# A change to a kernel

A Trainium2 kernel in Tile for eight cores. Each change is traced through the code before it is run; then its result is given, and at the end why.

## The reference

~~~python
import jax, jax.numpy as jnp
from jax import lax
import numpy as np
D_MODEL = 1024
BATCH = 1
SEQ = 1024
DEPTH = 1
CHUNK = 64
MIX_WIDTH = D_MODEL
CONV_CH = MIX_WIDTH // 2
CONV_WIDTH = 31
CONV_GROUPS = 8
HGRN_WIDTH = MIX_WIDTH - CONV_CH
HGRN_HEADS = 4
HGRN_DK = HGRN_WIDTH // HGRN_HEADS
HGRN_DV = HGRN_WIDTH // HGRN_HEADS
IN_COLS = 2 * CONV_CH + 4 * HGRN_WIDTH
D_FF = 4 * D_MODEL
RMS_EPS = 1e-6
GN_EPS = 1e-5
kernel_name = "hymba_conformer_hgrn2_adaln_block"
def _rms(x, w):
    xf = x.astype(jnp.float32)
    y = xf * lax.rsqrt(jnp.mean(xf * xf, axis=-1, keepdims=True) + RMS_EPS)
    return (y * w.astype(jnp.float32)).astype(x.dtype)
def _conv_mixer(u_val, u_gate, w_dw, b_dw, gn_gain, gn_bias):
    B, S, _ = u_val.shape
    u = u_val * jax.nn.sigmoid(u_gate)
    y = lax.conv_general_dilated(
        u, w_dw[:, None, :].astype(u.dtype), window_strides=(1,),
        padding=[(CONV_WIDTH - 1, 0)],
        dimension_numbers=("NWC", "WIO", "NWC"),
        feature_group_count=CONV_CH) + b_dw
    yf = y.astype(jnp.float32).reshape(B, S, CONV_GROUPS, CONV_CH // CONV_GROUPS)
    mu = jnp.mean(yf, axis=-1, keepdims=True)
    var = jnp.mean(jnp.square(yf - mu), axis=-1, keepdims=True)
    yf = ((yf - mu) * lax.rsqrt(var + GN_EPS)).reshape(B, S, CONV_CH)
    yf = yf * gn_gain.astype(jnp.float32) + gn_bias.astype(jnp.float32)
    return jax.nn.silu(yf).astype(u_val.dtype)
def _hgrn2(q, fl, i, g, lb, g_out):
    B, S, _ = q.shape
    N = S // CHUNK
    f32 = jnp.float32
    qf = jax.nn.silu(q.astype(f32))
    f = lb + (1.0 - lb) * jax.nn.sigmoid(fl.astype(f32))
    logf = jnp.log(f)
    k = 1.0 - f
    v = i.astype(f32)
    def to_chunks(t, d):
        return t.reshape(B, N, CHUNK, HGRN_HEADS, d).transpose(1, 0, 3, 2, 4)
    qc, kc, lc = to_chunks(qf, HGRN_DK), to_chunks(k, HGRN_DK), to_chunks(logf, HGRN_DK)
    vc = to_chunks(v, HGRN_DV)
    causal = jnp.tril(jnp.ones((CHUNK, CHUNK), dtype=bool))
    def step(state, inp):
        qb, kb, vb, lb_ = inp
        cum = jnp.cumsum(lb_, axis=2)
        diff = cum[:, :, :, None, :] - cum[:, :, None, :, :]
        decay = jnp.exp(jnp.where(causal[None, None, :, :, None], diff, -jnp.inf))
        att = jnp.einsum("bhtk,bhsk,bhtsk->bhts", qb, kb, decay)
        o = jnp.einsum("bhts,bhsv->bhtv", att, vb) + \
            jnp.einsum("bhtk,bhkv->bhtv", qb * jnp.exp(cum), state)
        last = cum[:, :, -1:, :]
        state = jnp.exp(last[:, :, 0, :])[..., None] * state + \
            jnp.einsum("bhsk,bhsv->bhkv", kb * jnp.exp(last - cum), vb)
        return state, o
    s0 = jnp.zeros((B, HGRN_HEADS, HGRN_DK, HGRN_DV), f32)
    _, oc = lax.scan(step, s0, (qc, kc, vc, lc))
    o = oc.transpose(1, 0, 3, 2, 4).reshape(B, S, HGRN_HEADS, HGRN_DV)
    o = _rms(o, g_out.reshape(HGRN_HEADS, HGRN_DV))
    o = o * jax.nn.silu(g.astype(f32).reshape(B, S, HGRN_HEADS, HGRN_DV))
    return o.reshape(B, S, HGRN_WIDTH).astype(q.dtype)
def setup_float32(seed: int = 0) -> dict:
    key = jax.random.key(0)
    ks = jax.random.split(key, 20)
    nrm = jax.random.normal
    L, D = DEPTH, D_MODEL
    return {
        "x": nrm(ks[0], (BATCH, SEQ, D), jnp.float32),
        "c": nrm(ks[1], (BATCH, D), jnp.float32),
        "w_ada": nrm(ks[2], (L, D, 6 * D), jnp.float32) * D ** -0.5,
        "b_ada": nrm(ks[3], (L, 6 * D), jnp.float32) * 0.02,
        "lb_logits": nrm(ks[4], (L + 1, HGRN_WIDTH), jnp.float32) * 0.1,
        "g_pre_mix": 1.0 + 0.02 * nrm(ks[5], (L, D), jnp.float32),
        "w_in": nrm(ks[6], (L, D, IN_COLS), jnp.float32) * D ** -0.5,
        "b_in": nrm(ks[7], (L, IN_COLS), jnp.float32) * 0.02,
        "w_dw": nrm(ks[8], (L, CONV_WIDTH, CONV_CH), jnp.float32) * CONV_WIDTH ** -0.5,
        "b_dw": nrm(ks[9], (L, CONV_CH), jnp.float32) * 0.02,
        "gn_gain": 1.0 + 0.02 * nrm(ks[10], (L, CONV_CH), jnp.float32),
        "gn_bias": nrm(ks[11], (L, CONV_CH), jnp.float32) * 0.02,
        "g_hgrn_out": 1.0 + 0.02 * nrm(ks[12], (L, HGRN_WIDTH), jnp.float32),
        "w_out": nrm(ks[13], (L, MIX_WIDTH, D), jnp.float32) * MIX_WIDTH ** -0.5,
        "g_post_mix": 1.0 + 0.02 * nrm(ks[14], (L, D), jnp.float32),
        "g_pre_ffn": 1.0 + 0.02 * nrm(ks[15], (L, D), jnp.float32),
        "w_up": nrm(ks[16], (L, D, D_FF), jnp.float32) * D ** -0.5,
        "w_down": nrm(ks[17], (L, D_FF, D), jnp.float32) * D_FF ** -0.5,
        "g_post_ffn": 1.0 + 0.02 * nrm(ks[18], (L, D), jnp.float32),
    }
def reference_float32(x, c, w_ada, b_ada, lb_logits, g_pre_mix, w_in, b_in, w_dw, b_dw, gn_gain,
              gn_bias, g_hgrn_out, w_out, g_post_mix, g_pre_ffn, w_up, w_down, g_post_ffn):
    lb_all = jnp.cumsum(jax.nn.softmax(lb_logits.astype(jnp.float32), axis=0), axis=0)
    c_act = jax.nn.silu(c)
    for l in range(DEPTH):
        mod = c_act @ w_ada[l] + b_ada[l]
        sh_m, sc_m, gt_m, sh_f, sc_f, gt_f = [m[:, None, :] for m in jnp.split(mod, 6, axis=-1)]
        h = _rms(x, g_pre_mix[l]) * (1.0 + sc_m) + sh_m
        p = h @ w_in[l] + b_in[l]
        o0 = 2 * CONV_CH
        cv = _conv_mixer(p[..., :CONV_CH], p[..., CONV_CH:o0],
                         w_dw[l], b_dw[l], gn_gain[l], gn_bias[l])
        W = HGRN_WIDTH
        hg = _hgrn2(p[..., o0:o0 + W], p[..., o0 + W:o0 + 2 * W],
                    p[..., o0 + 2 * W:o0 + 3 * W], p[..., o0 + 3 * W:o0 + 4 * W],
                    lb_all[l], g_hgrn_out[l])
        y = jnp.concatenate([cv, hg], axis=-1) @ w_out[l]
        x = x + gt_m * _rms(y, g_post_mix[l])
        h = _rms(x, g_pre_ffn[l]) * (1.0 + sc_f) + sh_f
        y = jnp.square(jax.nn.relu(h @ w_up[l])) @ w_down[l]
        x = x + gt_f * _rms(y, g_post_ffn[l])
    return x
_first_inputs = setup_float32
def setup_float32(seed=0):
    import zlib
    import numpy as np
    out = dict(_first_inputs(seed))
    spreads = {}
    factors = {'lb_logits': 8.0,
     'g_pre_mix': 4.89,
     'b_in': 4.216,
     'b_dw': 53.928,
     'gn_gain': 200.0,
     'gn_bias': 200.0,
     'g_hgrn_out': 63.8,
     'g_post_mix': 43.292,
     'g_pre_ffn': 59.916,
     'g_post_ffn': 80.921}
    for name, (base, spread) in spreads.items():
        noise = np.random.default_rng([zlib.crc32(name.encode()), seed]).standard_normal(out[name].shape)
        drawn = base * np.exp(spread * noise) if base else spread * noise
        out[name] = __import__('jax').numpy.asarray(drawn.astype(out[name].dtype))
    for name, factor in factors.items():
        out[name] = (out[name] * factor).astype(out[name].dtype)
    return out
_narrow_inputs = setup_float32
def setup_float32(seed=0):
    out = dict(_narrow_inputs(seed))
    wider = {'gn_gain': 5.5, 'gn_bias': 5.96, 'g_hgrn_out': 3.39, 'g_pre_ffn': 3.09, 'g_post_ffn': 3.58}
    for name, times in wider.items():
        mean = out[name].mean()
        out[name] = (mean + times * (out[name] - mean)).astype(out[name].dtype)
    return out
_drawn_inputs = setup_float32
def setup_float32(seed=0):
    import zlib
    import numpy as np
    out = dict(_drawn_inputs(seed))
    spreads = {}
    factors = {}
    for name, (base, spread) in spreads.items():
        noise = np.random.default_rng([zlib.crc32(name.encode()), seed]).standard_normal(out[name].shape)
        drawn = base * np.exp(spread * noise) if base else spread * noise
        out[name] = __import__('jax').numpy.asarray(drawn.astype(out[name].dtype))
    for name, factor in factors.items():
        out[name] = (out[name] * factor).astype(out[name].dtype)
    return out
def setup_inputs():
    return {k: jnp.asarray(v).astype(jnp.bfloat16) for k, v in setup_float32(0).items()}
def reference(**inputs):
    out = reference_float32(**{k: v.astype(jnp.float32) for k, v in inputs.items()})
    return jax.tree.map(lambda v: v.astype(jnp.bfloat16), out)
~~~

## The kernel

This version passes the check below. Parts that the changes do not touch are left out, as marked.

~~~python
from contextlib import ExitStack
import numpy as np
import ml_dtypes
import concourse.tile as tile
import concourse.bass as bass
from concourse import mybir
from concourse.libnrt import PhysicalAddress, get_dma_mask_from_physical, logical_to_physical_core_id
from concourse.replica_groups import get_hbm_peer
A = mybir.ActivationFunctionType
OP = mybir.AluOpType
BF = mybir.dt.bfloat16
F32 = mybir.dt.float32
U16 = mybir.dt.uint16
I32 = mybir.dt.int32
ALL = [list(range(8))]
ENG = mybir.EngineType
T = 128
H = 32
W = T + H
# ... lines 20 to 24 left out
def kernel(tc, ins, outs):
# ... lines 26 to 38 left out
            rk[r, :, 9 + j] = 0.0 if j < r else -1e30
    rank_d = nc.inline_tensor(rk.reshape(1024, 17), name="k_rank")
    with (
# ... lines 42 to 48 stand in the diff
        def sb(name, shape, dt=F32, tag=None):
            return cp.tile(list(shape), dt, name=name, tag=tag or name)
        wada = ins["w_ada"][0]
# ... lines 52 to 59 left out
        def wload(dst, src, depth=2, after=None):
            d = nc.sync.dma_start(out=dst, in_=src)
            if after is not None:
# ... lines 63 to 72 left out
        xt = sb("xt", [128, 1024], BF)
        nc.sync.dma_start(out=xt[:], in_=ins["x"][0, bass.ds(pid * 128, 128), :])
        xh = sb("xh", [H, 1024], BF)
        nc.sync.dma_start(out=xh[:], in_=ins["x"][0, bass.ds((pid * 128 + 992) % 1024, H), :])
        COL = {"uv": 0, "ug": 512, "q": 1024, "fl": 1536, "i": 2048, "g": 2560}
        wt = {}
        def load_in(nm, after=None):
            t = wp.tile([128, 8, 512], BF, name="w_" + nm, tag="w")
            wload(t[:], win[:, :, COL[nm]:COL[nm] + 512], after=after)
            wt[nm] = t
        wt["ug"] = wp.tile([128, 8, 512], BF, name="w_ug", tag="w")
        wload(wt["ug"][:, :, 0:256], win[:, :, COL["ug"]:COL["ug"] + 256])
# ... lines 85 to 87 left out
        rkt = sb("rkt", [128, 17])
        nc.sync.dma_start(out=rkt[:], in_=rank_d[bass.ds(pid * 128, 128), :])
        def pload(name, items, eng):
            t = sb(name, [128, 128], BF)
            at, rows = 0, {}
            for nm, ap in items:
                n = ap.shape[0]
                eng.dma_start(out=t[at:at + n, :], in_=ap)
                rows[nm] = (at, at + n)
                at += n
            return t, rows, at
        def pr(nm):
            return ins[nm].rearrange("o (k p) -> (o k) p", p=128)
        pack1, rows1, np1 = pload("pack1", (("b_ada", pr("b_ada")), ("g_pre_mix", pr("g_pre_mix")),
                                            ("lb", pr("lb_logits"))), nc.scalar)
        brow = sb("brow", [1, 3584], BF)
        nc.gpsimd.dma_start(out=brow[0:1, 0:3072], in_=ins["b_in"][:, :])
        nc.gpsimd.dma_start(out=brow[0:1, 3072:3584], in_=ins["b_dw"][:, :])
        pack2, rows2, np2 = pload("pack2", tuple((nm, pr(nm)) for nm in (
            "g_pre_ffn", "g_post_mix", "g_post_ffn", "gn_gain", "gn_bias", "g_hgrn_out")), nc.gpsimd)
        ident = cst[:, 0:128]
        gmat = cst[:, 128:256]
        cmask = cst[:, 256:384].bitcast(U16)
        ones_row = sb("ones_row", [1, W], BF)
        nc.vector.memset(ones_row[:], 1.0)
        omat = sb("omat", [128, 128], BF)
        nc.vector.memset(omat[:], 1.0 / 128)
        onesm = sb("onesm", [128, 128], BF)
        nc.vector.memset(onesm[:], 1.0)
        eps6 = sb("eps6", [128, 1])
        nc.vector.memset(eps6[:], 1e-6)
# ... lines 119 to 132 stand in the diff
        ce = sb("ce", [128, 1])
        nc.scalar.activation(ce[:], cps[:], A.Exp, scale=-1.0)
        nc.vector.tensor_scalar(ce[:], ce[:], 1.0, None, op0=OP.add)
        nc.vector.reciprocal(ce[:], ce[:])
        csil = sb("csil", [128, 1], BF)
        nc.vector.tensor_tensor(csil[:], cps[:], ce[:], op=OP.mult)
        def matvec(w, n, name):
            mp = bank(name, [128, n])
            for f in range(n):
                nc.tensor.matmul(mp[:, f:f + 1], w[:, f * 128:(f + 1) * 128], csil[:], start=True, stop=True)
            ms = sb(name + "_s", [128, n])
            return ms, nc.vector.tensor_copy(ms[:], mp[:])
        m1, m1i = matvec(wa1, 16, "m1")
        mod1 = sb("mod1", [128, 8, 16])
        mod2 = sb("mod2", [128, 8, 32])
        sall = sb("sall", [128, 8, 260], I32)
        cc1 = ctx.enter_context(tc.collective(replica_groups=ALL, shared_outs=[mod1[:], mod2[:], sall[:]], sems=3))
        def gather(dst, src, i):
            cc1.remote_dma_broadcast_einops(dst[:], src[:], remote_sem=cc1.sems[i], repeat="R p f -> S p R f")
            cc1.wait_inc(cc1.sems[i], 16, acquire=[dst[:]])
        gather(mod1, m1, 0)
        wload(wt["ug"][:, :, 256:512], win[:, :, COL["ug"] + 256:COL["ug"] + 512], after=m1i)
        for nm in ("uv", "fl", "i", "q"):
            load_in(nm)
        wa2 = wp.tile([128, 4096], BF, name="wa2", tag="w")
        wload(wa2[:], wada[:, 2048:6144])
        ups, dns, wo = [], [], []
        def load_up(j):
            t = wp.tile([128, 8, 512], BF, name=f"up{j}", tag="w")
            wload(t[:], wup[:, :, j * 512:(j + 1) * 512])
            ups.append(t)
        def load_dn(j):
# ... lines 165 to 176 stand in the diff
            return par[nm] if i is None else par[nm][:, i:i + 1]
        unpack(pack1, rows1, np1)
        wdp = bank("wdp", [128, 4, 32], BF)
        for c in range(4):
            nc.tensor.transpose(wdp[:, c, 0:31], wdw[:, c * 128:(c + 1) * 128], ident[0:31, 0:31])
        wdT16 = sb("wdT16", [128, 4, 31], BF)
        nc.vector.tensor_copy(wdT16[:], wdp[:, :, 0:31])
        wd = sb("wd", [128, 4, 31, 128], BF)
        def build_wd(eng, c):
            for j0 in range(0, 31, 8):
                n = min(8, 31 - j0)
                if eng is nc.gpsimd:
                    eng.affine_select(out=wd[:, c, j0:j0 + n], in_=wdT16[:, c, j0:j0 + n, None].to_broadcast([128, n, 128]),
                                      compare_op=OP.is_equal, fill=0.0, base=0, pattern=[[0, n], [-1, 128]],
                                      channel_multiplier=1)
                else:
                    eng.tensor_tensor(wd[:, c, j0:j0 + n], ident[:, None, :].to_broadcast([128, n, 128]),
                                      wdT16[:, c, j0:j0 + n, None].to_broadcast([128, n, 128]), op=OP.mult)
        build_wd(nc.gpsimd, 0)
# ... lines 196 to 214 stand in the diff
        ssh = sb("ssh", [128, 1])
        nc.scalar.activation(junk[0:H], xh[:], A.Square, accum_out=ssh[0:H])
        rsh = rstd(ssh, H, 1.0 / 1024, eps6, "rsh")
        dgh = sb("dgh", [H, H], BF)
        nc.vector.tensor_scalar(dgh[:], ident[0:H, 0:H], rsh[0:H, 0:1], None, op0=OP.mult)
# ... lines 220 to 347 stand in the diff
        for c in range(2):
            t = wp.tile([128, 8, 512], BF, name=f"wo{c}", tag="w")
# ... lines 350 to 434 stand in the diff
                for i in range(NB):
                    t0 = c * 64 + 8 * i
# ... lines 437 to 447 stand in the diff
        nc.vector.tensor_tensor(mb[:], mod2v[:], P("b_ada")[:, 16:48], op=OP.add)
# ... lines 449 to 459 stand in the diff
                                    compare_op=OP.is_equal, fill=0.0, base=0, pattern=[[0, 8], [-1, 128]],
                                    channel_multiplier=1)
            return dg
        def gate_rows(dg, name, tag):
            out = sb(name, [128, 1024], F32, tag=tag)
            for c in range(2):
                gp = bank(f"{name}_p{c}")
                nc.tensor.matmul(gp[:], onesm[:], dg[:, 4 * c:4 * c + 4, :].rearrange("p k f -> p (k f)"),
                                 start=True, stop=True)
# ... lines 469 to 528 stand in the diff
        tail = sb("tail", [128, 2, 1024], F32, tag="kp8")
        tmp, x1 = tail[:, 0], tail[:, 1]
        half = [slice(0, 512), slice(512, 1024)]
        for c in range(2):
            nc.scalar.activation(junk[:, half[c]], y1[c][:], A.Square, accum_out=s2[:, c:c + 1])
            nc.vector.tensor_tensor(tmp[:, half[c]], y1[c][:], gtm[:, half[c]], op=OP.mult)
        nc.vector.tensor_tensor(s2[:, 0:1], s2[:, 0:1], s2[:, 1:2], op=OP.add)
        rm = rstd(s2[:, 0:1], 128, 1.0 / 1024, eps6, "rm")
        x1b = sb("x1b", [128, 1024], BF, tag="cum")
        for c in range(2):
            nc.vector.scalar_tensor_tensor(x1b[:, half[c]], tmp[:, half[c]], rm[:, 0:1], xt[:, half[c]],
                                           op0=OP.mult, op1=OP.add)
            nc.scalar.activation(junk[:, half[c]], x1b[:, half[c]], A.Square, accum_out=s2[:, 2 + c:3 + c])
        nc.vector.tensor_tensor(s2[:, 2:3], s2[:, 2:3], s2[:, 3:4], op=OP.add)
        rf = rstd(s2[:, 2:3], 128, 1.0 / 1024, eps6, "rf")
        dgf = sb("dgf", [128, 128], BF)
        nc.vector.tensor_scalar(dgf[:], ident, rf[:, 0:1], None, op0=OP.mult)
# ... lines 546 to 551 stand in the diff
                                    op0=OP.mult, op1=OP.add)
            h2i = nc.scalar.activation(h2[:, k + 4, :], hps[1][:, k, :], A.Identity, bias=bfv[:, k + 4:k + 5],
                                       scale=af[:, k + 4:k + 5])
        nc.gpsimd.tensor_tensor(x1, tmp, rm[:, 0:1].to_broadcast([128, 1024]), op=OP.mult)
        nc.gpsimd.tensor_tensor(x1, x1, xt[:], op=OP.add)
        h2p = sb("h2p", [128, 8, T], BF, tag="qe")
        yrecv = sb("yrecv", [128, 1024], BF, tag="dd")
        oall = sb("oall", [128, 2, 8, 512], BF, tag="wd")
# ... lines 560 to 563 left out
        def to_neighbour(dst, src, sem):
            for arm in tc.SwitchCoreId([ENG.Pool], n=128):
# ... lines 566 to 572 left out
        hids = sb("hids", [128, 2, 16, T], BF, tag="sall")
        hidO, hidP = hids[:, 0], hids[:, 1]
        def up(j, src, hid, name):
            p = bank(f"{name}{j}", [128, 4, T])
# ... lines 577 to 580 left out
            rl = cp.tile([128, 4, T], F32, name=f"rl{name}{j}", tag="kdif", bufs=3)
            nc.vector.tensor_scalar(rl[:], p[:], 0.0, None, op0=OP.max)
            nc.scalar.activation(hid[:, 4 * j:4 * j + 4, :], rl[:], A.Square)
# ... lines 584 to 586 left out
        gtf = gate_rows(dgt, "gtf", "wa1")
# ... lines 588 to 591 left out
        yp = [bank(f"yp{c}") for c in range(2)]
        ysend = sb("ysend", [128, 1024], BF, tag="d2")
        for c in range(2):
# ... lines 595 to 597 left out
            if c == 0:
                nc.scalar.activation(ysend[:, half[c]], yp[c][:], A.Copy)
# ... lines 600 to 602 left out
        y2 = [bank(f"y2{c}") for c in range(2)]
        tmp2 = sb("tmp2", [128, 1024], F32, tag="gtm")
        for c in range(2):
# ... lines 606 to 608 left out
            nc.tensor.matmul(y2[c][:], ident, yrecv[:, half[c]], start=False, stop=True)
# ... lines 610 to 633 left out
~~~

## The check

Each version is built for the chip and then run in the instruction-level simulator with its race detector on. The run must end, and the outputs must be finite and agree with the reference within bounds. A version can fail by a data race, a semaphore race, a deadlock, NaN or inf, wrong values, a read of memory that it has not written, or a refusal by the build. The simulator fills memory that was never written with NaN and refuses most reads of bytes that still belong to an earlier tile. Tile gives a tile its slot at its first write; tiles of one tag take their slots in the order in which the code first writes them, while other ready work may be reordered; a deadlock over slots is found when the kernel is built. The race detector takes semaphore waits and drains, with what follows from them, as order. Queue order serves between TensorE's matmuls and transposes, except in the row-tile case below; on another engine it does not order a compute instruction's write after an earlier compute instruction's read, whatever the distance. It also counts as data races, when nothing orders them, two engines on one PSUM bank and 32-partition quadrant, reads included; two matmuls from different row tiles of one tiling mode into one bank and quadrant; and two Pool instructions in which different Q7 cores both read or both write the same 16 partitions, the cores being counted from each operand's start partition. A wait on an engine's compute instruction covers its earlier compute instructions. Most reads of SBUF or PSUM bytes last written under another tensor's name are refused, padding included.

## Change 1, to the kernel above

~~~diff
--- before.py
+++ after.py
@@ -42,7 +42,7 @@
         tc.sbuf_pool(name="cst", bufs=1) as cp,
         tc.sbuf_pool(name="wring", bufs=10) as wp,
         tc.tile_pool(name="ps", bufs=8, space=bass.MemoryType.PSUM) as psp,
-        tc.manual_schedule(engines={ENG.PE}),
+        tc.manual_schedule(engines={ENG.PE, ENG.Activation, ENG.DVE, ENG.Pool}),
     ):
         def bank(name, shape=(128, 512), dt=F32):
             return psp.tile(list(shape), dt, name=name, tag="b")
@@ -119,14 +119,14 @@
         eps5 = sb("eps5", [128, 1])
         nc.vector.memset(eps5[:], 1e-5)
         rmask = sb("rmask", [128, 4, T])
-        nc.gpsimd.memset(rmask[:], 1.0)
-        nc.gpsimd.memset(rmask[:, :, 0:1], 0.0)
+        nc.vector.memset(rmask[:], 1.0)
+        nc.vector.memset(rmask[:, :, 0:1], 0.0)
         kp = sb("kp", [128, NB, 8, 64], BF, tag="kp8")
         nc.vector.memset(kp[:].rearrange("p i c t -> p (i c t)").bitcast(F32), 0.0)
         ones8 = sb("ones8", [128, 8])
         nc.vector.memset(ones8[:], 1.0)
         attS = sb("attS", [128, 4, T], BF)
-        nc.gpsimd.memset(attS[:], 0.0)
+        nc.vector.memset(attS[:], 0.0)
         ctx = ExitStack()
         cps = bank("cps", [128, 1])
         nc.tensor.matmul(cps[:], crow[0:1, :], ones_row[0:1, 0:1], start=True, stop=True)
@@ -165,12 +165,25 @@
             t = wp.tile([128, 4, 1024], BF, name=f"dn{j}", tag="w")
             wload(t[:], wdn[j])
             dns.append(t)
+        def rstd(ssq, n, inv, eps, name):
+            t = sb(name, [128, 1])
+            nc.scalar.activation(t[0:n], ssq[0:n], A.Ln, bias=eps[0:n], scale=inv)
+            nc.scalar.activation(t[0:n], t[0:n], A.Exp, scale=-0.5)
+            return t
+        junk = sb("junk", [128, 1024], BF)
+        ssx = sb("ssx", [128, 2])
+        nc.scalar.activation(junk[:, 0:512], xt[:, 0:512], A.Square, accum_out=ssx[:, 0:1])
+        nc.vector.tensor_tensor_reduce(junk[:, 512:1024], xt[:, 512:1024], xt[:, 512:1024], 1.0, 0.0, OP.mult, OP.add, ssx[:, 1:2])
+        nc.vector.tensor_tensor(ssx[:, 0:1], ssx[:, 0:1], ssx[:, 1:2], op=OP.add)
+        rsx = rstd(ssx[:, 0:1], 128, 1.0 / 1024, eps6, "rsx")
+        dgx = sb("dgx", [128, 128], BF)
+        nc.vector.tensor_scalar(dgx[:], ident, rsx[:, 0:1], None, op0=OP.mult)
         par = {}
         def unpack(pk, rows, n):
             pps = bank("pps", [128, n], BF)
             nc.tensor.transpose(pps[:], pk[0:n, :], ident[0:n, 0:n])
             pt = sb(f"par{n}", [128, n])
-            tc.keep_in_program_order(nc.vector.tensor_copy(pt[:], pps[:]))
+            nc.vector.tensor_copy(pt[:], pps[:])
             for nm, (x0, x1_) in rows.items():
                 par[nm] = pt[:, x0:x1_]
         def P(nm, i=None):
@@ -196,19 +209,6 @@
         build_wd(nc.gpsimd, 1)
         build_wd(nc.gpsimd, 2)
         build_wd(nc.gpsimd, 3)
-        def rstd(ssq, n, inv, eps, name):
-            t = sb(name, [128, 1])
-            nc.scalar.activation(t[0:n], ssq[0:n], A.Ln, bias=eps[0:n], scale=inv)
-            nc.scalar.activation(t[0:n], t[0:n], A.Exp, scale=-0.5)
-            return t
-        junk = sb("junk", [128, 1024], BF)
-        ssx = sb("ssx", [128, 2])
-        nc.scalar.activation(junk[:, 0:512], xt[:, 0:512], A.Square, accum_out=ssx[:, 0:1])
-        nc.vector.tensor_tensor_reduce(junk[:, 512:1024], xt[:, 512:1024], xt[:, 512:1024], 1.0, 0.0, OP.mult, OP.add, ssx[:, 1:2])
-        nc.vector.tensor_tensor(ssx[:, 0:1], ssx[:, 0:1], ssx[:, 1:2], op=OP.add)
-        rsx = rstd(ssx[:, 0:1], 128, 1.0 / 1024, eps6, "rsx")
-        dgx = sb("dgx", [128, 128], BF)
-        nc.vector.tensor_scalar(dgx[:], ident, rsx[:, 0:1], None, op0=OP.mult)
         xps = [bank(f"xps{g}", [128, 4, T]) for g in range(2)]
         for k in range(8):
             nc.tensor.matmul(xps[k // 4][:, k % 4, :], xt[:, k * 128:(k + 1) * 128], dgx[:], start=True, stop=True)
@@ -220,128 +220,151 @@
         xhp = bank("xhp", [128, 8, H])
         for k in range(8):
             nc.tensor.matmul(xhp[:, k, :], xh[:, k * 128:(k + 1) * 128], dgh[:], start=True, stop=True)
-        bsh, bsc = P("b_ada")[:, 0:8], P("b_ada")[:, 8:16]
-        modv = sb("modv", [128, 16])
-        nc.vector.tensor_reduce(modv[:], mod1[:].rearrange("p r f -> p f r"), mybir.AxisListType.X, OP.add)
-        am = sb("am", [128, 8])
-        bm = sb("bm", [128, 8])
-        nc.vector.scalar_tensor_tensor(am[:], modv[:, 8:16], 1.0, bsc, op0=OP.add, op1=OP.add)
-        nc.vector.tensor_tensor(am[:], am[:], P("g_pre_mix"), op=OP.mult)
-        nc.vector.tensor_tensor(bm[:], modv[:, 0:8], bsh, op=OP.add)
+        unpack(pack2, rows2, np2)
         hT = sb("hT", [128, 8, W], BF)
-        hh = sb("hh", [128, 8, H], F32, tag="yd0")
-        nc.vector.tensor_tensor(hh[:], xhp[:], am[:, :, None].to_broadcast([128, 8, H]), op=OP.mult)
-        nc.vector.tensor_tensor(hT[:, :, 0:H], hh[:], bm[:, :, None].to_broadcast([128, 8, H]), op=OP.add)
-        for k in range(4):
-            nc.vector.tensor_scalar(hT[:, k, H:W], xps[0][:, k, :], am[:, k:k + 1], bm[:, k:k + 1],
-                                    op0=OP.mult, op1=OP.add)
-        for k in range(4, 8):
-            nc.scalar.activation(hT[:, k, H:W], xps[1][:, k - 4, :], A.Identity, bias=bm[:, k:k + 1],
-                                 scale=am[:, k:k + 1])
-        unpack(pack2, rows2, np2)
+        def modulate():
+            bsh, bsc = P("b_ada")[:, 0:8], P("b_ada")[:, 8:16]
+            modv = sb("modv", [128, 16])
+            nc.vector.tensor_reduce(modv[:], mod1[:].rearrange("p r f -> p f r"), mybir.AxisListType.X, OP.add)
+            am = sb("am", [128, 8])
+            bm = sb("bm", [128, 8])
+            nc.vector.scalar_tensor_tensor(am[:], modv[:, 8:16], 1.0, bsc, op0=OP.add, op1=OP.add)
+            nc.vector.tensor_tensor(am[:], am[:], P("g_pre_mix"), op=OP.mult)
+            nc.vector.tensor_tensor(bm[:], modv[:, 0:8], bsh, op=OP.add)
+            hh = sb("hh", [128, 8, H], F32, tag="yd0")
+            nc.vector.tensor_tensor(hh[:], xhp[:], am[:, :, None].to_broadcast([128, 8, H]), op=OP.mult)
+            nc.vector.tensor_tensor(hT[:, :, 0:H], hh[:], bm[:, :, None].to_broadcast([128, 8, H]), op=OP.add)
+            for k in range(4):
+                nc.vector.tensor_scalar(hT[:, k, H:W], xps[0][:, k, :], am[:, k:k + 1], bm[:, k:k + 1],
+                                        op0=OP.mult, op1=OP.add)
+            for k in range(4, 8):
+                nc.scalar.activation(hT[:, k, H:W], xps[1][:, k - 4, :], A.Identity, bias=bm[:, k:k + 1],
+                                     scale=am[:, k:k + 1])
+        gps = [bank(f"gps{i}", [128, 2, W]) for i in range(2)]
+        vps = [bank(f"vps{i}", [128, 2, W]) for i in range(2)]
+        def bias_cm(nm, c, out, n):
+            o = COL[nm] + c * 128
+            nc.tensor.matmul(out, brow[0:1, o:o + 128], ones_row[0:1, 0:n], start=True, stop=False,
+                             skip_group_check=True)
         def proj_cm(nm, c, out, n):
-            o = COL[nm] + c * 128
-            nc.tensor.matmul(out, brow[0:1, o:o + 128], ones_row[0:1, 0:n], start=True, stop=False)
             for k in range(8):
                 nc.tensor.matmul(out, wt[nm][:, k, c * 128:(c + 1) * 128], hT[:, k, W - n:W],
-                                 start=False, stop=(k == 7))
-        def sigm(e, clamp=1e18):
-            if clamp is not None:
-                nc.vector.tensor_scalar(e, e, clamp, None, op0=OP.min)
-            nc.scalar.activation(e, e, A.Ln, bias=1.0)
-            nc.scalar.activation(e, e, A.Exp, scale=-1.0)
-        gps = [bank(f"gps{i}", [128, 2, W]) for i in range(2)]
-        for c in range(4):
-            proj_cm("ug", c, gps[c // 2][:, c % 2, :], W)
-        vps = [bank(f"vps{i}", [128, 2, W]) for i in range(2)]
-        for c in range(4):
-            proj_cm("uv", c, vps[c // 2][:, c % 2, :], W)
+                                 start=False, stop=(k == 7), skip_group_check=True)
+        for c in range(4):
+            bias_cm("ug", c, gps[c // 2][:, c % 2, :], W)
+            bias_cm("uv", c, vps[c // 2][:, c % 2, :], W)
+        modulate()
         lbm = sb("lbm", [128, 4])
-        tc.keep_in_program_order(nc.vector.tensor_tensor(lbm[:], P("lb")[:, 0:4], P("lb")[:, 4:8], op=OP.max))
+        nc.vector.tensor_tensor(lbm[:], P("lb")[:, 0:4], P("lb")[:, 4:8], op=OP.max)
         lbe = sb("lbe", [128, 2, 4])
         nc.vector.tensor_tensor(lbe[:, 0, :], P("lb")[:, 0:4], lbm[:], op=OP.subtract)
         nc.vector.tensor_tensor(lbe[:, 1, :], P("lb")[:, 4:8], lbm[:], op=OP.subtract)
         nc.scalar.activation(lbe[:], lbe[:], A.Exp)
-        ue = [sb(f"ue{i}", [128, 2, W]) for i in range(2)]
-        u = sb("u", [128, 4, W], BF)
-        for i in range(2):
-            nc.scalar.activation(ue[i][:], gps[i][:], A.Exp, scale=-1.0)
-            sigm(ue[i][:])
         nc.vector.tensor_tensor(lbm[:], lbe[:, 0, :], lbe[:, 1, :], op=OP.add)
         nc.vector.reciprocal(lbm[:], lbm[:])
         lb = sb("lb", [128, 4])
         oml = sb("oml", [128, 4])
         nc.vector.tensor_tensor(lb[:], lbe[:, 0, :], lbm[:], op=OP.mult)
         nc.vector.tensor_tensor(oml[:], lbe[:, 1, :], lbm[:], op=OP.mult)
+        def clampv(e, c):
+            nc.vector.tensor_scalar(e, e, c, None, op0=OP.min)
+        def lnexp(e):
+            nc.scalar.activation(e, e, A.Ln, bias=1.0)
+            nc.scalar.activation(e, e, A.Exp, scale=-1.0)
+        ue = [sb("ue0", [128, 2, W], F32, tag="xh"), sb("ue1", [128, 2, W])]
+        u = sb("u", [128, 4, W], BF)
+        fps = [bank(f"fps{i}", [128, 2, T]) for i in range(2)]
+        for c in range(4):
+            bias_cm("fl", c, fps[c // 2][:, c % 2, :], T)
+        for c in range(4):
+            proj_cm("ug", c, gps[c // 2][:, c % 2, :], W)
+            if c % 2:
+                nc.scalar.activation(ue[c // 2][:], gps[c // 2][:], A.Exp, scale=-1.0)
+                clampv(ue[c // 2][:], 1e18)
+                lnexp(ue[c // 2][:])
+        for c in range(4):
+            proj_cm("uv", c, vps[c // 2][:, c % 2, :], W)
+            if c % 2:
+                i = c // 2
+                nc.vector.tensor_tensor(u[:, 2 * i:2 * i + 2, :], vps[i][:], ue[i][:], op=OP.mult)
+                nc.vector.tensor_scalar(u[:, 2 * i:2 * i + 2, 0:H], u[:, 2 * i:2 * i + 2, 0:H], rkt[:, 0:1], None,
+                                        op0=OP.mult)
+        fe = sb("fe", [128, 4, T], F32, tag="fe")
+        lf = sb("lf", [128, 4, T], F32, tag="lf")
+        fr1 = sb("fr1", [128, 4, T], F32, tag="fr1")
+        cum = sb("cum", [128, 4, T])
+        kk = sb("kk", [128, 4, T], BF)
+        kdec = sb("kdec", [128, 4, T], BF)
+        hv = [slice(0, 2), slice(2, 4)]
         for i in range(2):
-            nc.vector.tensor_tensor(u[:, 2 * i:2 * i + 2, :], vps[i][:], ue[i][:], op=OP.mult)
-            nc.vector.tensor_scalar(u[:, 2 * i:2 * i + 2, 0:H], u[:, 2 * i:2 * i + 2, 0:H], rkt[:, 0:1], None, op0=OP.mult)
-        fps = bank("fps", [128, 4, T])
-        for c in range(4):
-            proj_cm("fl", c, fps[:, c, :], T)
-        fe = sb("fe", [128, 4, T], F32, tag="fe")
-        nc.scalar.activation(fe[:], fps[:], A.Exp, scale=-1.0)
-        nc.vector.tensor_scalar(fe[:], fe[:], 5e8, None, op0=OP.min)
-        lf = sb("lf", [128, 4, T], F32, tag="lf")
-        for h in range(4):
-            nc.scalar.activation(lf[:, h, :], fe[:, h, :], A.Ln, bias=1.0, scale=lb[:, h:h + 1])
-        fr1 = sb("fr1", [128, 4, T], F32, tag="fr1")
-        nc.scalar.activation(fr1[:], fe[:], A.Ln, bias=1.0)
-        nc.vector.tensor_tensor(lf[:], lf[:], fr1[:], op=OP.subtract)
-        cum = sb("cum", [128, 4, T])
-        nc.vector.tensor_tensor_scan(cum[:].rearrange("p h t -> p (h t)"), rmask[:].rearrange("p h t -> p (h t)"),
-                                     lf[:].rearrange("p h t -> p (h t)"), 0.0, OP.mult, OP.add)
-        fr2 = fr1
-        nc.scalar.activation(fr2[:], fr1[:], A.Exp, scale=-1.0)
+            for c in (2 * i, 2 * i + 1):
+                proj_cm("fl", c, fps[i][:, c % 2, :], T)
+            nc.scalar.activation(fe[:, hv[i], :], fps[i][:], A.Exp, scale=-1.0)
+            clampv(fe[:, hv[i], :], 5e8)
         yps = [bank(f"yps{i}", [128, 2, T]) for i in range(2)]
-        def conv(c):
-            o = yps[c // 2][:, c % 2, :]
-            nc.tensor.matmul(o, brow[0:1, 3072 + c * 128:3200 + c * 128], ones_row[0:1, 0:T], start=True, stop=False)
-            for j in range(31):
-                nc.tensor.matmul(o, wd[:, c, j, :], u[:, c, 2 + j:2 + j + T], start=False, stop=(j == 30))
+        for c in range(4):
+            nc.tensor.matmul(yps[c // 2][:, c % 2, :], brow[0:1, 3072 + c * 128:3200 + c * 128], ones_row[0:1, 0:T],
+                             start=True, stop=False, skip_group_check=True)
+        def conv(c, js=range(31)):
+            for j in js:
+                nc.tensor.matmul(yps[c // 2][:, c % 2, :], wd[:, c, j, :], u[:, c, 2 + j:2 + j + T], start=False,
+                                 stop=(j == 30), skip_group_check=True)
         conv(0)
         ips = bank("ips", [128, 512])
         nc.tensor.matmul(ips[:], ones_row[0:1, 0:T], brow[0:1, COL["i"]:COL["i"] + 512], start=True, stop=False)
         for k in range(8):
             nc.tensor.matmul(ips[:], hT[:, k, H:W], wt["i"][:, k, :], start=False, stop=(k == 7))
-        conv(1)
-        kk = sb("kk", [128, 4, T], BF)
-        for h in range(4):
-            nc.vector.scalar_tensor_tensor(kk[:, h, :], fe[:, h, :], oml[:, h:h + 1], fr2[:, h, :],
-                                           op0=OP.mult, op1=OP.mult)
-        kdec = sb("kdec", [128, 4, T], BF)
-        for h in range(4):
-            nc.scalar.activation(kdec[:, h, :], cum[:, h, :], A.Exp, scale=-1.0, bias=cum[:, h, T - 1:T])
+        for i in range(2):
+            for h in (2 * i, 2 * i + 1):
+                nc.scalar.activation(lf[:, h, :], fe[:, h, :], A.Ln, bias=1.0, scale=lb[:, h:h + 1])
+            nc.scalar.activation(fr1[:, hv[i], :], fe[:, hv[i], :], A.Ln, bias=1.0)
+            nc.vector.tensor_tensor(lf[:, hv[i], :], lf[:, hv[i], :], fr1[:, hv[i], :], op=OP.subtract)
+            nc.vector.tensor_tensor_scan(cum[:, hv[i], :].rearrange("p h t -> p (h t)"),
+                                         rmask[:, hv[i], :].rearrange("p h t -> p (h t)"),
+                                         lf[:, hv[i], :].rearrange("p h t -> p (h t)"), 0.0, OP.mult, OP.add)
+        for i in range(2):
+            nc.scalar.activation(fr1[:, hv[i], :], fr1[:, hv[i], :], A.Exp, scale=-1.0)
+            for h in (2 * i, 2 * i + 1):
+                nc.vector.scalar_tensor_tensor(kk[:, h, :], fe[:, h, :], oml[:, h:h + 1], fr1[:, h, :],
+                                               op0=OP.mult, op1=OP.mult)
+            for h in (2 * i, 2 * i + 1):
+                nc.scalar.activation(kdec[:, h, :], cum[:, h, :], A.Exp, scale=-1.0, bias=cum[:, h, T - 1:T])
+            nc.vector.tensor_tensor(kdec[:, hv[i], :], kdec[:, hv[i], :], kk[:, hv[i], :], op=OP.mult)
+        spk = sb("spk", [128, 260], I32)
+        nc.vector.tensor_copy(spk[:, 256:260].bitcast(F32), cum[:, :, T - 1])
         v = sb("v", [128, 512], BF)
         nc.scalar.activation(v[:], ips[:], A.Copy)
-        spk = sb("spk", [128, 260], I32)
-        nc.vector.tensor_copy(spk[:, 256:260].bitcast(F32), cum[:, :, T - 1])
-        nc.vector.tensor_tensor(kdec[:], kdec[:], kk[:], op=OP.mult)
         kdp = bank("kdp", [128, 4, 128], BF)
         for h in range(4):
             nc.tensor.transpose(kdp[:, h, :], kdec[:, h, :], ident)
         kdT = sb("kdT", [128, 4, 128], BF)
         nc.vector.tensor_copy(kdT[:], kdp[:])
+        conv(1, range(0, 14))
         sps = bank("sps", [128, 4, 128])
         for h in range(4):
             nc.tensor.matmul(sps[:, h, :], kdT[:, h, :], v[:, h * 128:(h + 1) * 128], start=True, stop=True)
+        conv(1, range(14, 31))
         cumc = cum[:].rearrange("p h (c t) -> p (h c) t", c=2)
+        cumb = cum[:].rearrange("p h (n b) -> p (h n) b", b=8)
         kkc = kk[:].rearrange("p h (c t) -> p (h c) t", c=2)
         kd_ = {}
-        def kdif(i, eng):
+        def kdif(i):
             n = 8 * (i + 1)
             kd_[i] = cp.tile([128, 8, 64], F32, name=f"kdif{i}", tag="kdif", bufs=3)
-            eng.tensor_tensor(kd_[i][:, :, 0:n], cumc[:, :, 8 * i + 3:8 * i + 4].to_broadcast([128, 8, n]),
-                              cumc[:, :, 0:n], op=OP.subtract)
-        def kpart(i):
+            nc.gpsimd.tensor_tensor(kd_[i][:, :, 0:n], cumc[:, :, 8 * i + 3:8 * i + 4].to_broadcast([128, 8, n]),
+                                    cumc[:, :, 0:n], op=OP.subtract)
+        def kexp(i):
             n = 8 * (i + 1)
-            e = nc.scalar.activation(kp[:, i, :, 0:n], kd_[i][:, :, 0:n], A.Exp)
-            if i == 3:
-                tc.keep_in_program_order(e)
+            nc.scalar.activation(kp[:, i, :, 0:n], kd_[i][:, :, 0:n], A.Exp)
+        def kmul(i):
+            n = 8 * (i + 1)
             nc.vector.tensor_tensor(kp[:, i, :, 0:n], kp[:, i, :, 0:n], kkc[:, :, 0:n], op=OP.mult)
+        d2 = sb("d2", [128, 64, 8])
+        dd = sb("dd", [128, 4, T])
+        nc.vector.tensor_tensor(d2[:], cumb, cumb[:, :, 3:4].to_broadcast([128, 64, 8]), op=OP.subtract)
         for i in range(3):
-            kdif(i, nc.gpsimd)
-            kpart(i)
+            kdif(i)
+            kexp(i)
         spk_i = nc.scalar.activation(spk[:, 0:256].bitcast(BF), sps[:].rearrange("p h v -> p (h v)"), A.Copy)
         gather(sall, spk, 1)
         load_in("g", after=spk_i)
@@ -350,85 +373,95 @@
             wload(t[:], wout[:, :, c * 512:(c + 1) * 512])
             wo.append(t)
         load_up(0)
-        m2, _ = matvec(wa2, 32, "m2")
-        gather(mod2, m2, 2)
-        qps = bank("qps", [128, 4, T])
-        for c in range(4):
-            proj_cm("q", c, qps[:, c, :], T)
-        conv(2)
+        for i in range(3):
+            kmul(i)
         cvT = sb("cvT", [128, 4, T], BF, tag="kdT")
         yb, yd, ysq, yr, mps, vrs = ({} for _ in range(6))
-        def gn_a(i):
+        def gn_copy(i):
             yb[i] = sb(f"yb{i}", [128, 2, T], BF)
             nc.scalar.activation(yb[i][:], yps[i][:], A.Copy)
+        def gn_mean(i):
             mps[i] = bank(f"mps{i}", [128, 2, T])
             nc.tensor.matmul(mps[i][:].rearrange("p c t -> p (c t)"), gmat, yb[i][:].rearrange("p c t -> p (c t)"),
                              start=True, stop=True)
-        def gn_b(i):
+        def gn_sub(i):
             yd[i] = sb(f"yd{i}", [128, 2, T], F32, tag=f"yd{i}")
             nc.vector.tensor_tensor(yd[i][:], yb[i][:], mps[i][:], op=OP.subtract)
+        def gn_sq(i):
             ysq[i] = sb(f"ysq{i}", [128, 2, T], BF)
             nc.scalar.activation(ysq[i][:], yd[i][:], A.Square)
+        def gn_var(i):
             vrs[i] = bank(f"vrs{i}", [128, 2, T])
             nc.tensor.matmul(vrs[i][:].rearrange("p c t -> p (c t)"), gmat, ysq[i][:].rearrange("p c t -> p (c t)"),
                              start=True, stop=True)
-        def gn_c(i):
+        def gn_rs(i):
             yr[i] = sb(f"yr{i}", [128, 2, T])
             nc.scalar.activation(yr[i][:], vrs[i][:], A.Ln, bias=eps5[:])
             nc.scalar.activation(yr[i][:], yr[i][:], A.Exp, scale=-0.5)
+        def gn_aff(i):
             nc.vector.tensor_tensor(yd[i][:], yd[i][:], yr[i][:], op=OP.mult)
             for c in range(2):
                 nc.vector.tensor_scalar(yd[i][:, c, :], yd[i][:, c, :], P("gn_gain", 2 * i + c),
                                         P("gn_bias", 2 * i + c), op0=OP.mult, op1=OP.add)
             nc.vector.tensor_scalar(yr[i][:], yd[i][:], -40.0, None, op0=OP.max)
-        def gn_d(i):
+        def gn_silu(i):
             nc.scalar.activation(yr[i][:], yr[i][:], A.Exp, scale=-1.0)
-            nc.scalar.activation(yr[i][:], yr[i][:], A.Ln, bias=1.0)
-            nc.scalar.activation(yr[i][:], yr[i][:], A.Exp, scale=-1.0)
+            lnexp(yr[i][:])
+        def gn_out(i):
             nc.vector.tensor_tensor(cvT[:, 2 * i:2 * i + 2, :], yd[i][:], yr[i][:], op=OP.mult)
         qe = sb("qe", [128, 4, T], F32, tag="qe")
         qf = sb("qf", [128, 4, T], BF)
         qx = sb("qx", [128, 4, T], BF)
         ab = sb("ab", [128, 4, T], BF)
         q2 = sb("q2", [128, 4, T], BF)
-        dd = sb("dd", [128, 4, T])
-        d2 = sb("d2", [128, 64, 8])
-        cumb = cum[:].rearrange("p h (n b) -> p (h n) b", b=8)
-        gn_a(0)
-        conv(3)
-        kdif(3, nc.gpsimd)
-        kpart(3)
-        gn_b(0)
-        kdif(4, nc.gpsimd)
-        kpart(4)
-        nc.gpsimd.tensor_tensor(d2[:], cumb, cumb[:, :, 3:4].to_broadcast([128, 64, 8]), op=OP.subtract)
+        m2, _ = matvec(wa2, 32, "m2")
+        gather(mod2, m2, 2)
+        qps = bank("qps", [128, 4, T])
+        for c in range(4):
+            bias_cm("q", c, qps[:, c, :], T)
+        gn_copy(0)
+        for c in range(2):
+            proj_cm("q", c, qps[:, c, :], T)
+        gn_mean(0)
+        kdif(3)
+        kexp(3)
+        gn_sub(0)
+        kmul(3)
+        gn_sq(0)
+        kdif(4)
+        kexp(4)
+        kmul(4)
+        for c in range(2, 4):
+            proj_cm("q", c, qps[:, c, :], T)
+        gn_var(0)
+        kdif(5)
+        nc.scalar.activation(qe[:], qps[:], A.Exp, scale=-1.0)
+        clampv(qe[:], 1e18)
+        gn_rs(0)
+        kexp(5)
+        lnexp(qe[:])
+        kmul(5)
+        kdif(6)
+        gn_aff(0)
+        nc.vector.tensor_tensor(qf[:], qps[:], qe[:], op=OP.mult)
+        nc.scalar.activation(q2[:].rearrange("p h t -> p (h t)"), d2[:].rearrange("p n b -> p (n b)"), A.Exp)
+        kexp(6)
+        kdif(7)
         nc.gpsimd.tensor_tensor(dd[:], cum[:], cum[:, :, 63:64].to_broadcast([128, 4, T]), op=OP.subtract)
-        kdif(5, nc.gpsimd)
-        kpart(5)
-        ggp = bank("ggp", [128, 4, T])
-        for c in range(2):
-            proj_cm("g", c, ggp[:, c, :], T)
-        gn_a(1)
-        for c in range(2, 4):
-            proj_cm("g", c, ggp[:, c, :], T)
-        nc.scalar.activation(qe[:], qps[:], A.Exp, scale=-1.0)
-        gn_c(0)
-        sigm(qe[:])
-        gn_b(1)
-        nc.scalar.activation(q2[:].rearrange("p h t -> p (h t)"), d2[:].rearrange("p n b -> p (n b)"), A.Exp)
-        nc.vector.tensor_tensor(qf[:], qps[:], qe[:], op=OP.mult)
         nc.vector.tensor_tensor(q2[:], q2[:], qf[:], op=OP.mult)
-        kdif(6, nc.gpsimd)
-        kpart(6)
-        kdif(7, nc.gpsimd)
-        kpart(7)
+        kmul(6)
+        nc.scalar.activation(qx[:], cum[:], A.Exp)
+        kexp(7)
+        nc.vector.tensor_tensor(qx[:], qx[:], qf[:], op=OP.mult)
+        kmul(7)
+        gn_silu(0)
         nc.scalar.activation(ab[:, :, 0:64], dd[:, :, 0:64], A.Exp, scale=-1.0)
         nc.scalar.activation(ab[:, :, 64:128], dd[:, :, 64:128], A.Exp)
         nc.vector.tensor_tensor(ab[:, :, 0:64], ab[:, :, 0:64], kk[:, :, 0:64], op=OP.mult)
         nc.vector.tensor_tensor(ab[:, :, 64:128], ab[:, :, 64:128], qf[:, :, 64:128], op=OP.mult)
-        gn_c(1)
-        nc.scalar.activation(qx[:], cum[:], A.Exp)
-        nc.vector.tensor_tensor(qx[:], qx[:], qf[:], op=OP.mult)
+        gn_out(0)
+        conv(2)
+        conv(3)
         aps_ = bank("aps", [128, 4, T])
         for h in range(4):
             for c in range(2):
@@ -437,11 +470,55 @@
                     nc.tensor.matmul(aps_[c * 64:c * 64 + 64, h, t0:t0 + 8], kp[:, i, h * 2 + c, :],
                                      q2[:, h, t0:t0 + 8], start=True, stop=True)
             nc.tensor.matmul(aps_[0:64, h, 64:128], ab[:, h, 0:64], ab[:, h, 64:128], start=True, stop=True)
+        ldec = sall[:, :, 256:260].bitcast(F32)
+        lm = sb("lm", [128, 4, 8])
+        lp = sb("lp", [128, 4, 8])
+        nc.vector.tensor_tensor(lm[:], ldec.rearrange("p j h -> p h j"),
+                                rkt[:, None, 1:9].to_broadcast([128, 4, 8]), op=OP.mult)
+        for h in range(4):
+            nc.vector.tensor_tensor_scan(lp[:, h, :], ones8[:], lm[:, h, :], 0.0, OP.mult, OP.add)
+        nc.vector.tensor_tensor(lm[:], lp[:, :, 7:8].to_broadcast([128, 4, 8]), lp[:], op=OP.subtract)
+        nc.vector.tensor_tensor(lm[:], lm[:], rkt[:, None, 9:17].to_broadcast([128, 4, 8]), op=OP.add)
+        nc.scalar.activation(lm[:], lm[:], A.Exp)
+        gjt = {}
+        def gscale(j, eng):
+            gj = gjt[j] = cp.tile([128, 4, 128], BF, name=f"gj{j}", tag="gj", bufs=7)
+            sj = sall[:, j, 0:256].bitcast(BF).rearrange("p (h v) -> p h v", h=4)
+            if eng is nc.scalar:
+                for h in range(4):
+                    nc.scalar.activation(gj[:, h, :], sj[:, h, :], A.Copy, scale=lm[:, h, j:j + 1])
+            else:
+                eng.tensor_tensor(gj[:], sj, lm[:, :, j:j + 1].to_broadcast([128, 4, 128]), op=OP.mult)
+        gscale(1, nc.gpsimd)
+        gscale(0, nc.vector)
+        gscale(2, nc.vector)
+        gscale(3, nc.scalar)
+        gn_copy(1)
+        gscale(4, nc.vector)
         nc.vector.copy_predicated(attS[0:64], cmask[0:64, None, :].to_broadcast([64, 4, T]), aps_[0:64])
         nc.vector.copy_predicated(attS[64:128, :, 64:128], cmask[64:128, None, 64:128].to_broadcast([64, 4, 64]),
                                   aps_[64:128, :, 64:128])
-        for j in range(1, 4):
-            load_up(j)
+        ggp = bank("ggp", [128, 4, T])
+        for c in range(4):
+            bias_cm("g", c, ggp[:, c, :], T)
+        gn_mean(1)
+        gn_sub(1)
+        gn_sq(1)
+        gscale(5, nc.scalar)
+        gscale(6, nc.vector)
+        for c in range(2):
+            proj_cm("g", c, ggp[:, c, :], T)
+        gn_var(1)
+        for c in range(2, 4):
+            proj_cm("g", c, ggp[:, c, :], T)
+        gn_rs(1)
+        gn_aff(1)
+        ge = sb("ge", [128, 4, T], F32, tag="fe")
+        nc.scalar.activation(ge[:], ggp[:], A.Exp, scale=-1.0)
+        gn_silu(1)
+        clampv(ge[:], 1e18)
+        gn_out(1)
+        lnexp(ge[:])
         mod2v = sb("mod2v", [128, 32])
         nc.vector.tensor_reduce(mod2v[:], mod2[:].rearrange("p r f -> p f r"), mybir.AxisListType.X, OP.add)
         mb = sb("mb", [128, 32])
@@ -449,11 +526,11 @@
         ggs = sb("ggs", [128, 16])
         nc.vector.tensor_tensor(ggs[:, 0:8], mb[:, 0:8], P("g_post_mix"), op=OP.mult)
         nc.vector.tensor_tensor(ggs[:, 8:16], mb[:, 24:32], P("g_post_ffn"), op=OP.mult)
+        gsb = sb("gsb", [128, 16], BF)
+        nc.vector.tensor_copy(gsb[:], ggs[:])
         af = sb("af", [128, 8])
         nc.vector.scalar_tensor_tensor(af[:], mb[:, 16:24], 1.0, P("g_pre_ffn"), op0=OP.add, op1=OP.mult)
         bfv = mb[:, 8:16]
-        gsb = sb("gsb", [128, 16], BF)
-        nc.vector.tensor_copy(gsb[:], ggs[:])
         def gate_diag(i, name):
             dg = sb(name + "_d", [128, 8, 128], BF, tag="dg")
             nc.gpsimd.affine_select(out=dg[:], in_=gsb[:, 8 * i:8 * i + 8, None].to_broadcast([128, 8, 128]),
@@ -469,60 +546,41 @@
                 nc.scalar.activation(out[:, c * 512:(c + 1) * 512], gp[:], A.Copy)
             return out
         dgm = gate_diag(0, "gtm")
-        gtm = gate_rows(dgm, "gtm", "gtm")
-        ldec = sall[:, :, 256:260].bitcast(F32)
-        lm = sb("lm", [128, 4, 8])
-        lp = sb("lp", [128, 4, 8])
-        ge = sb("ge", [128, 4, T], F32, tag="fe")
-        nc.scalar.activation(ge[:], ggp[:], A.Exp, scale=-1.0)
-        gn_d(0)
-        nc.vector.tensor_tensor(lm[:], ldec.rearrange("p j h -> p h j"),
-                                rkt[:, None, 1:9].to_broadcast([128, 4, 8]), op=OP.mult)
-        for h in range(4):
-            nc.vector.tensor_tensor_scan(lp[:, h, :], ones8[:], lm[:, h, :], 0.0, OP.mult, OP.add)
-        nc.vector.tensor_tensor(lm[:], lp[:, :, 7:8].to_broadcast([128, 4, 8]), lp[:], op=OP.subtract)
-        nc.vector.tensor_tensor(lm[:], lm[:], rkt[:, None, 9:17].to_broadcast([128, 4, 8]), op=OP.add)
-        nc.scalar.activation(lm[:], lm[:], A.Exp)
-        sigm(ge[:])
-        gn_d(1)
-        ops_ = bank("ops", [128, 4, T])
-        for h in range(4):
-            nc.tensor.matmul(ops_[:, h, :], v[:, h * 128:(h + 1) * 128], attS[:, h, :],
-                             start=(h == 0), stop=False, skip_group_check=True)
-        for j in range(7):
-            gj = cp.tile([128, 4, 128], BF, name=f"gj{j}", tag="gj", bufs=5)
-            sj = sall[:, j, 0:256].bitcast(BF).rearrange("p (h v) -> p h v", h=4)
-            if j in (1, 4):
-                for h in range(4):
-                    nc.scalar.activation(gj[:, h, :], sj[:, h, :], A.Copy, scale=lm[:, h, j:j + 1])
-            else:
-                eng = nc.gpsimd if j == 3 else nc.vector
-                eng.tensor_tensor(gj[:], sj, lm[:, :, j:j + 1].to_broadcast([128, 4, 128]), op=OP.mult)
-            for h in range(4):
-                nc.tensor.matmul(ops_[:, h, :], gj[:, h, :], qx[:, h, :], start=False, stop=(j == 6),
-                                 skip_group_check=True)
+        ops_ = [bank(f"ops{i}", [128, 2, T]) for i in range(2)]
+        osq = sb("osq", [128, 4, T], BF, tag="kdec")
+        for i in range(2):
+            for h in (2 * i, 2 * i + 1):
+                nc.tensor.matmul(ops_[i][:, h % 2, :], v[:, h * 128:(h + 1) * 128], attS[:, h, :],
+                                 start=(h % 2 == 0), stop=False, skip_group_check=True)
+            for j in range(7):
+                for h in (2 * i, 2 * i + 1):
+                    nc.tensor.matmul(ops_[i][:, h % 2, :], gjt[j][:, h, :], qx[:, h, :], start=False, stop=(j == 6),
+                                     skip_group_check=True)
+            nc.scalar.activation(osq[:, hv[i], :], ops_[i][:], A.Square)
         for h in range(4):
             nc.vector.scalar_tensor_tensor(ge[:, h, :], ggp[:, h, :], P("g_hgrn_out", h), ge[:, h, :],
                                            op0=OP.mult, op1=OP.mult)
-        osq = sb("osq", [128, 4, T], BF, tag="kdec")
-        nc.scalar.activation(osq[:], ops_[:], A.Square)
         y1 = [bank(f"y1{c}") for c in range(2)]
+        hgT = sb("hgT", [128, 4, T], BF, tag="ab")
         def yproj(c, ks):
             for k in ks:
                 src = cvT[:, k, :] if k < 4 else hgT[:, k - 4, :]
                 nc.tensor.matmul(y1[c][:], src, wo[c][:, k, :], start=(k == 0), stop=(k == 7))
-        oms = bank("oms", [128, 4, T])
-        nc.tensor.matmul(oms[:].rearrange("p c t -> p (c t)"), omat[:], osq[:].rearrange("p c t -> p (c t)"),
-                         start=True, stop=True)
-        yproj(0, range(4))
+        yproj(0, range(2))
+        oms = [bank(f"oms{i}", [128, 2, T]) for i in range(2)]
+        orr = sb("orr", [128, 4, T], F32, tag="fr1")
+        og = sb("og", [128, 4, T], F32, tag="lf")
+        for i in range(2):
+            nc.tensor.matmul(oms[i][:].rearrange("p c t -> p (c t)"), omat[:],
+                             osq[:, hv[i], :].rearrange("p c t -> p (c t)"), start=True, stop=True)
+            nc.scalar.activation(orr[:, hv[i], :], oms[i][:], A.Ln, bias=eps6[:])
+            nc.scalar.activation(orr[:, hv[i], :], orr[:, hv[i], :], A.Exp, scale=-0.5)
+            nc.vector.tensor_tensor(og[:, hv[i], :], ops_[i][:], ge[:, hv[i], :], op=OP.mult)
+        for i in range(2):
+            nc.vector.tensor_tensor(hgT[:, hv[i], :], og[:, hv[i], :], orr[:, hv[i], :], op=OP.mult)
+        yproj(0, range(2, 4))
         yproj(1, range(4))
-        orr = sb("orr", [128, 4, T], F32, tag="fr1")
-        nc.scalar.activation(orr[:], oms[:], A.Ln, bias=eps6[:])
-        nc.scalar.activation(orr[:], orr[:], A.Exp, scale=-0.5)
-        og = sb("og", [128, 4, T], F32, tag="lf")
-        nc.vector.tensor_tensor(og[:], ops_[:], ge[:], op=OP.mult)
-        hgT = sb("hgT", [128, 4, T], BF, tag="ab")
-        nc.vector.tensor_tensor(hgT[:], og[:], orr[:], op=OP.mult)
+        gtm = gate_rows(dgm, "gtm", "gtm")
         yproj(0, range(4, 8))
         yproj(1, range(4, 8))
         s2 = sb("s2", [128, 8])
@@ -546,6 +604,8 @@
         hps = [bank(f"hps{g}", [128, 4, T]) for g in range(2)]
         for k in (0, 4, 1, 5, 2, 6, 3, 7):
             nc.tensor.matmul(hps[k // 4][:, k % 4, :], x1b[:, k * 128:(k + 1) * 128], dgf[:], start=True, stop=True)
+        for j in range(1, 4):
+            load_up(j)
         h2 = sb("h2", [128, 8, T], BF, tag="rmask")
         for k in range(4):
             nc.vector.tensor_scalar(h2[:, k, :], hps[0][:, k, :], af[:, k:k + 1], bfv[:, k:k + 1],
~~~

### Trace

1. The diff, hunk by hunk.
 - `manual_schedule` now also covers Activation, DVE and Pool.
 - The `rmask` and `attS` memsets go from Pool to DVE.
 - `rstd`, `ssx`, `dgx` move before `unpack`; `unpack` loses its order pin.
 - `unpack(pack2)` moves before the modulation, now `modulate()`. `proj_cm` is split: a new `bias_cm` issues the bias matmul with `start=True`, `proj_cm` only the eight weight matmuls. `gps`, `vps`, `yps` keep two column blocks per bank; `fps` becomes two banks. `ue0` takes tag `xh`.
 - The gate chain `fe`/`lf`/`cum`/`kk`/`kdec` runs in halves; `conv` loses its own bias matmul.
 - `kpart` becomes `kexp`/`kmul`; the `gn_*` steps are split; `qps` gets four bias matmuls, then projections.
 - `gscale` moves ahead, with `gj` at `bufs=7`; `ggp` also gets bias matmuls first.
 - `ops_` and `oms` become two banks each; `gate_rows(dgm, ...)` moves after `yproj(1, range(4))`.
 - `load_up(1..3)` move after the `hps` matmuls.

2. Do fixed queues and eight PSUM slots of tag `b` form a cycle? First writes run `cps`, `m1`, `pps`, `wdp`, `xps0`, `xps1`, `xhp`, `pps` (second): eight. Then `gps0`, `vps0`, `gps1`, `vps1` need four slots. The reads that free `cps`, `m1`, `pps` and `wdp` are all written earlier, on ACT and DVE. At that point `xps0`, `xps1`, `xhp` and the second `pps` fill the other four. `fps0` can use the second `pps` slot, freed by the copy in `unpack(pack2)`; `fps1` needs `xps0`, `xps1` or `xhp`, whose readers sit in `modulate()`, written before `bias_cm("fl", ...)`. Nothing waits on a later instruction here.

3. The middle and last slots. When `yps1` is first written, `gps0/1`, `vps0/1`, `fps0/1` and `yps0/1` make eight at most, and the `gps` readers were written before. `ips`, `kdp` and `sps` follow those releases. Near the end `ggp`, `ops0`, `ops1`, `y10`, `oms0`, `oms1`, `y11` make seven, and the `gtm_p` banks use the eighth or one already read. `ggp` is last read by the `ge` multiply, written before `yproj`. No cycle shows.

4. SBUF rings. `kdif` has three slots: `kdif(3)` needs `kexp(0)`, `kdif(6)` needs `kexp(3)`, `kdif(7)` needs `kexp(4)`, each written earlier. `gj` has seven tiles in seven slots. `ue0` needs 2*160*4 = 1280 bytes in tag `xh`, whose first tile has 1024*2 = 2048; the last `xh` readers are the `Square` and the `xhp` matmuls, both earlier, and `ue0` is wholly written by `Exp` before `clampv`. These close.

5. Weight ring, ten slots: `ug`, `uv`, `fl`, `i`, `q`, `wa2`, `g`, `wo0`, `wo1`, `up0` are ten; `up1` takes the slot of `ug`, read long before. The later `load_up` only delays. The `gather` order 0, 1, 2 is kept, and each send is written before its own wait. Nothing fails there.

6. Does splitting the bias from the projection keep the accumulation groups? Lines: `nc.tensor.matmul(out, brow[0:1, o:o + 128], ones_row[0:1, 0:n], start=True, stop=False, skip_group_check=True)`, and later `nc.tensor.matmul(out, wt[nm][:, k, ...], hT[...], start=False, ...)`. Bank `gps0` is `[128, 2, W]`, W = 160 float32: columns 0-159 for c = 0, 160-319 for c = 1, 1280 bytes in one 2 KiB bank. All 128 partitions are written, so all quadrants.

7. The bits of `gps0` by hand. The bias of c = 0 with `start=True` clears the bank's bits, writes 0-159 and sets those bits. The bias of c = 1 with `start=True` comes next on that bank. The Trainium skill's PSUM page states that a first matmul clears the written-bits, not the data, over the whole 2 KiB bank in the quadrants it writes. So bits 0-159 are now clear and only 160-319 set.

8. Then `proj_cm("ug", 0, ...)`: k = 0 with `start=False` meets clear bits in 0-159, so by the same page it overwrites, and the bias there is gone. k = 1 to 7 accumulate on that. For c = 1 the bits are set, so k = 0 adds to the bias. Result: c = 1 is right, c = 0 lacks `b_in`. `gps1` repeats it with c = 2 lost and c = 3 kept; `vps0` and `vps1` likewise. The interleave of `ug` and `uv` makes no difference, as the two use different banks.

9. The other places. `fps0/1`: c = 0 and 2 lose the bias. `yps`: the four `brow[0:1, 3072 + c * 128:...]` matmuls each have `start=True`, so c = 0 and 2 lose `b_dw` when `j = 0` overwrites. `qps` and `ggp` hold four blocks of 128 columns in one 2 KiB bank: the fourth `start=True` clears the first three, so c = 0, 1, 2 lose their bias.
 In the earlier `proj_cm` each block's bias was directly followed by its eight matmuls before the next block's `start=True`, so later clears met a finished group. `ips` still has one group for the bank and is right.

10. Could the clear be narrower in the check's model? The kernel's earlier `ops_` used `start=(h == 0)` only and let h = 1, 2, 3 write with `start=False`; a correct result there needs the first matmul to clear the other columns too. Whole-bank clearing agrees with that passing version. `skip_group_check=True` silences the group check, so no refusal is shown.

11. Is the loss visible? `b_dw` is 0.02 * 53.928, about 1.08 in spread per channel. The group norm is over 64 channels; it removes only a group's mean, so a per-channel shift of about 1 remains in half the conv channels. It is then multiplied by `gn_gain` near 200 and goes through silu. `b_in` adds shifts of about 0.08 to the gates. All numbers stay finite: overwriting is with a fresh product.

12. Engine legality: the moved memsets are on DVE into SBUF; Pool reads `sall`, `lm` and `cum`, all SBUF, never PSUM. `ops_[i]` in the `og` multiply is one PSUM input beside `ge` in SBUF. These close.

13. Weighed: no slot cycle, unwritten read or unordered access shows in the printed lines. The lost biases are certain on every schedule, since PE order is fixed. The forecast is a run that ends with finite but wrong outputs, the missing `b_dw` being the largest part.

Verdict before the run: it gives wrong values (chance of passing: 4 in 100).

### Result

The version gave wrong values.

~~~text
AssertionError: relative error 1.109728e-01 > 2e-2
assert 0.11097282473075094 < 0.02
~~~

## Trying a fix

Steps 7 to 9 found it: the relative error of 1.109728e-01 against 2e-2 fits the lost `b_in` and `b_dw` blocks. Each bank needs one `start=True`, on its first bias matmul: `c % 2 == 0` for `ug`, `uv`, `fl` and `yps`, `c == 0` for `q` and `g`.

~~~diff
--- before.py
+++ after.py
@@ -245,5 +245,6 @@
         def bias_cm(nm, c, out, n):
             o = COL[nm] + c * 128
-            nc.tensor.matmul(out, brow[0:1, o:o + 128], ones_row[0:1, 0:n], start=True, stop=False,
+            per_bank = 4 if nm in ("q", "g") else 2
+            nc.tensor.matmul(out, brow[0:1, o:o + 128], ones_row[0:1, 0:n], start=(c % per_bank == 0), stop=False,
                              skip_group_check=True)
         def proj_cm(nm, c, out, n):
@@ -305,5 +306,5 @@
         for c in range(4):
             nc.tensor.matmul(yps[c // 2][:, c % 2, :], brow[0:1, 3072 + c * 128:3200 + c * 128], ones_row[0:1, 0:T],
-                             start=True, stop=False, skip_group_check=True)
+                             start=(c % 2 == 0), stop=False, skip_group_check=True)
         def conv(c, js=range(31)):
             for j in js:
~~~

The first bias matmul clears the bank's bits; the later ones meet clear bits in their own columns, overwrite them and set them. Every weight matmul then adds to its bias, since no further clear hits the bank. PE order is fixed, and no count or space changes. The remaining risk is a second numerical fault that the lost biases hid; none shows in the printed lines, so a pass is likely. Chance of passing: 93 in 100.

The patched version passed the check.

The pass confirms that the repeated `start=True` flags within a bank caused the wrong values and shows no second fault in the check; the patched version was not run on a chip. The patch cures the fault and gives up nothing: the hoisted bias matmuls, the split banks and the manual queues all stay. The flags of the individual banks were not tested apart, so no single one is proven by itself.

## Why change 1 failed

The deciding rule is on the Trainium skill's PSUM page: a first matmul clears the written-bits of the whole 2 KiB bank in the quadrants it writes, whichever columns it names. Before the change, each block's bias matmul was directly followed by its own weight matmuls, so a later clear met a finished sum. The rule is measured on trn2, so a chip would lose the biases too.

The trace in hindsight. The forecast was right. Steps 6 to 8 decided it, with step 9 for the other banks, and they hold.

Step 11 is false in "it removes only a group's mean, so a per-channel shift of about 1 remains": the reference also multiplies by `lax.rsqrt(var + GN_EPS)`, so the shift is rescaled by the group's spread. It does not vanish, and the verdict needs only that it stays visible, not that it is about 1.

Steps 2 to 4 lean on left-out lines for some tiles. The patched version passes with the same slots, which settles those doubts for the simulator.

To carry over. When bias matmuls that open accumulation groups are hoisted ahead of the matmuls that add to them, check how many groups are open at once in one PSUM bank and quadrant. A `start=True` is safe there only while no earlier group still has a matmul to add. Groups that are open together, over disjoint columns, may therefore have it only on the first matmul issued.
